# A change to a kernel

A Trainium2 kernel in Tile. Each change is traced through the code before it is run; then its result is given, and at the end why.

## The inputs

From the reference program:

~~~python
D_MODEL = 1024
BATCH = 1
SEQ = 1024
DEPTH = 1
DEC_BATCH = 1
DEC_SEQ = 256
PAST_LEN = 128
D_PLE = 256
D_CONV = D_MODEL // 2
D_RWKV = D_MODEL // 2
HEAD_SIZE = 64
N_HEADS = D_RWKV // HEAD_SIZE
LORA_W = 64
LORA_A = 64
LORA_G = 128
D_FF = 11 * D_MODEL // 4
NORM_EPS = 1e-6
GN_EPS = HEAD_SIZE * 1e-5
IN_SIZES = (D_CONV, D_CONV, D_CONV, D_RWKV, D_RWKV, D_RWKV,
            LORA_W + LORA_A, LORA_W + LORA_A, LORA_G, D_MODEL, D_MODEL)
IN_COLS = sum(IN_SIZES)
kernel_name = 'hybrid_bidir_conv_rwkv7_encoder'
_drawn_inputs = setup_inputs
def setup_inputs(seed: int = 0) -> dict:
    key = jax.random.key(seed)
    ks = iter(jax.random.split(key, 48))
    L = DEPTH
    def nrm(shape, scale):
        return scale * jax.random.normal(next(ks), shape, jnp.float32)
    def gain(shape):
        return 1.0 + nrm(shape, 0.05)
    return {
        'x_prompt': nrm((BATCH, SEQ, D_MODEL), 1.0),
        'x_sample': nrm((DEC_BATCH, DEC_SEQ, D_MODEL), 1.0),
        'p_prompt': nrm((DEPTH, BATCH, SEQ, D_PLE), 1.0),
        'p_sample': nrm((DEPTH, DEC_BATCH, DEC_SEQ, D_PLE), 1.0),
        'norm_mix_pre': gain((L, D_MODEL)),
        'norm_mix_post': gain((L, D_MODEL)),
        'norm_ffn_pre': gain((L, D_MODEL)),
        'norm_ffn_post': gain((L, D_MODEL)),
        'norm_ple_post': gain((L, D_MODEL)),
        'w_in': nrm((L, D_MODEL, IN_COLS), D_MODEL ** -0.5),
        'conv_w': nrm((L, 3, D_CONV), 3 ** -0.5),
        'conv_b': nrm((L, D_CONV), 0.02),
        'w_branch_a': nrm((L, D_CONV, D_MODEL), D_CONV ** -0.5),
        'shift_mu': jax.random.uniform(next(ks), (L, 2, LORA_W + LORA_A), jnp.float32, 0.2, 0.8),
        'decay_w0': -3.0 + nrm((L, 2, D_RWKV), 1.5),
        'decay_w2': nrm((L, 2, LORA_W, D_RWKV), 0.1),
        'iclr_a0': nrm((L, 2, D_RWKV), 0.5),
        'iclr_a2': nrm((L, 2, LORA_A, D_RWKV), LORA_A ** -0.5),
        'gate_g2': nrm((L, LORA_G, D_RWKV), LORA_G ** -0.5),
        'k_k': 0.85 + nrm((L, D_RWKV), 0.05),
        'k_a': 1.0 + nrm((L, D_RWKV), 0.05),
        'r_k': nrm((L, N_HEADS, HEAD_SIZE), 0.1),
        'gn_w': gain((L, D_RWKV)),
        'gn_b': nrm((L, D_RWKV), 0.02),
        'w_branch_b': nrm((L, D_RWKV, D_MODEL), D_RWKV ** -0.5),
        'w_out': nrm((L, D_MODEL, D_MODEL), D_MODEL ** -0.5),
        'w_up': nrm((L, D_MODEL, 2 * D_FF), D_MODEL ** -0.5),
        'ffn_conv_w': nrm((L, 3, 2 * D_FF), 3 ** -0.5),
        'ffn_conv_b': nrm((L, 2 * D_FF), 0.02),
        'w_down': nrm((L, D_FF, D_MODEL), D_FF ** -0.5),
        'w_ple': nrm((L, D_PLE, D_MODEL), D_PLE ** -0.5),
        'w_ple_gate': nrm((L, D_MODEL, D_MODEL), D_MODEL ** -0.5),
    }
def setup_inputs(seed=0):
    import zlib
    import numpy as np
    out = dict(_drawn_inputs(seed))
    spreads = {}
    factors = {'conv_b': 4.466,
     'decay_w2': 3.699,
     'k_k': 3.633,
     'k_a': 3.395,
     'gn_w': 3.322,
     'gn_b': 8.0,
     'ffn_conv_b': 3.845}
    for name, (base, spread) in spreads.items():
        noise = np.random.default_rng([zlib.crc32(name.encode()), seed]).standard_normal(out[name].shape)
        drawn = base * np.exp(spread * noise) if base else spread * noise
        out[name] = __import__('jax').numpy.asarray(drawn.astype(out[name].dtype))
    for name, factor in factors.items():
        out[name] = (out[name] * factor).astype(out[name].dtype)
    return out
~~~

## The kernel

This version passes the check below. Parts that the changes do not touch are left out, as marked.

~~~python
import numpy as np
import concourse.bass as bass
import concourse.tile as tile
from concourse import mybir
F32 = mybir.dt.float32
F32R = mybir.dt.float32r
AF = mybir.ActivationFunctionType
ALU = mybir.AluOpType
PSUM = bass.MemoryType.PSUM
DRAM = bass.MemoryType.DRAM
D = 1024
T = 1280
NT = 10
NCH = 20
DC = 512
FF = 2816
TTS = ((0, 512), (512, 512), (1024, 256))
SEQS = ((0, 1024), (1024, 256))
EXPC = float(np.exp(-0.5))
OFF = dict(hc=0, b=512, c=1024, r=1536, k=2048, v=2560, zf=3072, zb=3200, gd=3328,
           gc=3456, gr=4480)
C_ID = 0
C_MQ = (128, 192)
C_MS = (256, 320)
C_WI = 384
C_IND = C_WI + 256
C_EARLY = C_IND + 2
# ... lines 28 to 30 left out
def constants():
# ... lines 32 to 36 left out
    c[:, C_MQ[0]:C_MQ[0] + 64] = s <= t
    c[:, C_MS[0]:C_MS[0] + 64] = s < t
    c[:, C_MQ[1]:C_MQ[1] + 64] = s >= t
    c[:, C_MS[1]:C_MS[1] + 64] = s > t
    c[:, C_SCAN:C_SCAN + 1300] = (np.arange(1300) % 65 != 0)[None, :]
    wi = np.zeros((128, 8, 32))
    for r in range(4):
        for cc in range(8):
            wi[r * 32:(r + 1) * 32, cc, 4 * cc + r] = 1
    c[:, C_WI:C_WI + 256] = wi.reshape(128, 256)
    for hp in range(4):
        for j in range(2):
            c[2 * hp + j, C_EB + hp * 128 + j * 64:C_EB + hp * 128 + (j + 1) * 64] = 1
# ... lines 50 to 52 left out
class B:
    def __init__(self, tc, I, O):
        self.tc, self.nc, self.I, self.O = tc, tc.nc, I, O
    def sb(self, pool, shape, dt=F32, tag=None, bufs=None):
        kw = {} if bufs is None else dict(bufs=bufs)
        return pool.tile(shape, dt, name=tag, tag=tag, **kw)
    def split(self, x, hi, lo, lo_eng=None):
        nc = self.nc
        nc.scalar.copy(hi, x)
        (lo_eng or nc.vector).tensor_tensor(lo, x, hi.bitcast(F32), ALU.subtract)
    def weight(self, pool, src, tag, bufs, lo_eng=None, raws=2, dma=None):
        nc = self.nc
        K, M = src.shape
        kt = K // 128
        raw = self.sb(pool, [128, kt, M], F32, "raw", raws)
        lo = self.sb(pool, [128, kt, M], F32R, tag + "l", bufs)
        hi = self.sb(pool, [128, kt, M], F32R, tag + "h", bufs)
        (dma or nc.sync).dma_start(raw, src.rearrange("(k p) m -> p k m", p=128))
        self.split(raw, hi, lo, lo_eng)
        return hi, lo
    def mm3(self, out, nk, st, mv, start=True, stop=True):
        nc = self.nc
        for k in range(nk):
            sh, sl = st(k)
            mh, ml = mv(k)
            nc.tensor.matmul(out, sh, mh, start=start and k == 0, stop=False)
            nc.tensor.matmul(out, sh, ml, start=False, stop=False)
            nc.tensor.matmul(out, sl, mh, start=False, stop=stop and k == nk - 1)
    def rsqrt(self, pool, ms, n, tag):
# ... lines 82 to 95 stand in the diff
        ss = self.sb(pool, [128, 1], F32, tag + "ss")
        nc.scalar.activation(junk, x, AF.Square, accum_out=ss)
        ms = self.sb(pool, [128, 1], F32, tag + "ms")
        nc.vector.tensor_scalar(ms, ss, 1.0 / D, 1e-6, ALU.mult, ALU.add)
        return self.rsqrt(pool, ms, 1, tag)
def build(tc, I, O, dbg=None, upto=99):
    b = B(tc, I, O)
    nc = tc.nc
    sb = b.sb
    V, A, G, PE, SP = nc.vector, nc.scalar, nc.gpsimd, nc.tensor, nc.sync
    def tok(name, i, n=1):
        if i < 8:
            return I[name + "_prompt"][0, i * 128:(i + n) * 128, :]
        return I[name + "_sample"][0, (i - 8) * 128:(i - 8 + n) * 128, :]
    def to_in(d, nm, hp, t, w=128):
        SP.dma_start(d_in[d][hp * 128:(hp + 1) * 128, :, IN[nm][0]:IN[nm][1]], t.rearrange("p (g t) -> p g t", t=w))
    def dump(name, ap):
        if dbg is not None and name in dbg:
            SP.dma_start(dbg[name], ap)
    open_pools = {}
    def pool(name, bufs=1, space=None, side=None):
        kw = {}
        if space is not None:
            kw["space"] = space
        if side is not None:
            kw["side"] = side
        cm = tc.tile_pool(name=name, bufs=bufs, **kw)
# ... lines 123 to 125 left out
    def close(*ps):
        for p in ps:
            open_pools.pop(id(p)).__exit__(None, None, None)
# ... lines 129 to 131 left out
    IN = dict(L=(0, 130), kd=(130, 258), nb=(258, 386), kk=(386, 514), r=(514, 642))
    d_v, d_g = dram([2, T, 256], "d_v"), dram([2, T, 256], "d_g")
    d_y = [dram([2, T, 256], f"d_y{d}") for d in range(2)]
    d_ob = dram([T, DC], "d_ob")
    d_yc = dram([DC, T], "d_yc")
    d_th = [dram([D, T], "d_thc"), dram([D, T], "d_thr")]
    d_x1 = dram([T, D], "d_x1")
    cp = pool("cp")
    cst = sb(cp, [128, C_EARLY], F32, "cst")
    SP.dma_start(cst, I["consts"][:, 0:C_EARLY])
    ident = cst[:, C_ID:C_ID + 128]
    ind = cst[:, C_IND:C_IND + 2]
    bon = sb(cp, [128, NT, 8], F32, "bon")
# ... lines 145 to 151 left out
    for i in range(NT):
# ... lines 153 to 155 left out
        rs = b.rms(p0, x, xs, "n0")
        V.scalar_tensor_tensor(xs, x, rs, gmix, ALU.mult, ALU.mult)
        for j in range(2):
            ps = sb(pt, [128, 4, 128], F32, "tp", 2)
# ... lines 160 to 168 left out
    PC, at = {}, 0
# ... lines 170 to 176 left out
    ps = sb(pt, [128, 4, 128], F32, "tp", 2)
    PE.transpose(ps[:, 0, 0:at], prow[0:at, :], ident[0:at, 0:at])
    V.tensor_copy(pcol[:, 0:at], ps[:, 0, 0:at])
    pc = lambda name, i: pcol[:, PC[name] + i:PC[name] + i + 1]
# ... lines 181 to 184 left out
    wp = pool("wp", 1, side="right")
    p1 = pool("p1", 1, side="right")
    def w_in(off, m=128):
        return I["w_in"][0, :, off:off + m]
    def block_cm(src, nbuf=2):
        hi, lo = b.weight(wp, src, "w", nbuf)
        ps = sb(pm, [128, 3 * 512], F32, "mm")
# ... lines 192 to 198 left out
    for d in range(2):
        lo = sb(p1, [128, DC], F32R, f"lwl{d}")
        hi = sb(p1, [128, DC], F32R, f"lwh{d}")
        raw = sb(p1, [128, DC], F32, "t2", 1)
# ... lines 203 to 208 left out
    for d in range(2):
        ps = block_cm(w_in(OFF["zf" if d == 0 else "zb"]))
# ... lines 211 to 216 left out
        for (s0, n), po in zip(SEQS, PADO):
            A.copy(z[:, po:po + n], ps[:, s0:s0 + n])
            sh = po - 1 if d == 0 else po + 1
# ... lines 220 to 226 left out
    psn = sb(pt, [128, NT, 8], F32, "tp", 2)
    for hp in range(4):
        ps = block_cm(w_in(OFF["k"] + hp * 128))
        k = sb(p1, [128, T], F32, f"k{hp}")
        A.copy(k, ps[:, 0:T])
        kk = sb(p1, [128, T], F32, f"kk{hp}")
# ... lines 233 to 242 left out
    psr = sb(pm, [128, 3 * 512], F32, "mm")
# ... lines 244 to 248 left out
    for hp in range(4):
        ps = sb(pm, [128, 3 * 512], F32, "mm")
# ... lines 251 to 255 left out
    psn = sb(pt, [128, NT, 8], F32, "tp", 2)
    for hp in range(4):
        ps = block_cm(w_in(OFF["r"] + hp * 128))
# ... lines 259 to 267 left out
    for d in range(2):
        for hp in range(4):
            hs = slice(hp * 128, (hp + 1) * 128)
            for which in range(2):
                rows = slice(64 * which, 64 * which + 64)
                ps = sb(pm, [128, 3 * 512], F32, "mm")
# ... lines 274 to 276 left out
                if which == 0:
                    L = sb(p1, [128, NCH, 65], F32, "o5", 4)
                    lo = 1 if d == 0 else 0
                    z0 = 0 if d == 0 else 64
                    V.memset(L[:, :, z0:z0 + 1], 0.0)
                    A.activation(L[:, :, lo:lo + 64], ps[:, 0:T].rearrange("p (c t) -> p c t", t=64), AF.Tanh,
                                 bias=half[:, 4 * d + hp:4 * d + hp + 1], scale=0.5)
                    V.tensor_scalar(L[:, :, lo:lo + 64], L[:, :, lo:lo + 64], 1.0, None, ALU.add)
                    Lf = L.rearrange("p c t -> p (c t)")
                    Lv = Lf if d == 0 else Lf[:, ::-1]
                    V.tensor_tensor_scan(Lv, scan_mask, Lv, 0.0, ALU.mult, ALU.add)
                    to_in(d, "L", hp, Lf, 130)
                else:
                    a = sb(p1, [128, T], F32, "o5", 4)
                    A.activation(a, ps[:, 0:T], AF.Tanh, bias=half[:, 8 + 4 * d + hp:8 + 4 * d + hp + 1], scale=0.5)
                    kd = sb(p1, [128, T], F32, "o5", 4)
                    V.tensor_scalar(kd, a, half[:, 16 + hp:17 + hp], half[:, 20 + hp:21 + hp], ALU.mult, ALU.add)
                    V.tensor_tensor(kd, kd, ks[hp], ALU.mult)
                    to_in(d, "kd", hp, kd)
                    V.tensor_scalar(a, a, -0.5, -0.5, ALU.mult, ALU.add)
                    V.tensor_tensor(a, a, kks[hp], ALU.mult)
                    to_in(d, "nb", hp, a)
    ps = block_cm(w_in(OFF["gd"]))
    gl = sb(p1, [128, T], F32R, "zl0")
    gh = sb(p1, [128, T], F32R, "zh0")
    g32 = sb(p1, [128, T], F32, "o5", 4)
    A.activation(g32, ps[:, 0:T], AF.Tanh, scale=0.5)
    V.tensor_scalar(g32, g32, 0.5, 0.5, ALU.mult, ALU.add)
    b.split(g32, gh, gl)
    g2l = sb(p1, [128, DC], F32R, "lwl0")
    g2h = sb(p1, [128, DC], F32R, "lwh0")
    raw = sb(p1, [128, DC], F32, "t2", 1)
    for par in range(2):
        SP.dma_start(raw[:, par * 256:(par + 1) * 256].rearrange("p (h v) -> p h v", v=64),
                     I["gate_g2"][0].rearrange("k (h p v) -> p k h v", p=2, v=64)[par])
    b.split(raw, g2h, g2l)
    for i in range(NT):
        tk = slice(i * 128, (i + 1) * 128)
        ps = sb(pt, [128, DC], F32, "tp", 2)
        b.mm3(ps, 1, lambda k: (gh[:, tk], gl[:, tk]), lambda k: (g2h, g2l))
        gt = sb(p1, [128, DC], F32, "o5", 4)
        A.copy(gt, ps)
        SP.dma_start(d_g[:, tk, :].rearrange("q t m -> t q m"), gt.rearrange("t (q m) -> t q m", q=2))
    close(p1, wp, pm, pt)
    pmm = pool("pmm", 2, PSUM)
    pg = pool("pg", 2, PSUM)
# ... lines 323 to 344 stand in the diff
                self.begin()
            for (t0, n), po in zip(TTS, PADS):
                ps = sb(pmm, [128, 512], F32, "mm")[:, 0:n]
                for k in range(8):
                    mm3(ps, (hi[:, k, :], lo[:, k, :]), ucm(t0, n)(k), k, 7)
# ... lines 350 to 370 stand in the diff
                for j in range(2):
                    tk = slice((2 * i2 + j) * 128, (2 * i2 + j + 1) * 128)
                    for k in range(8):
                        hi, lo = self.w[k // 4]
                        mm3(ps[:, j, :], (U[:, k, 0, tk], U[:, k, 1, tk]), (hi[:, k % 4, :], lo[:, k % 4, :]), k, 7)
                        yield 0.33
                vt = sb(wk, [128, 2, 256], F32, "gth", 2)
                A.copy(vt, ps)
                A.dma_start(d_v[self.par, i2 * 256:(i2 + 1) * 256, :].rearrange("(j p) m -> p j m", p=128), vt)
    def conv(i):
        def begin_hc():
            cv["p"] = sb(wk, [128, 1284], F32, "cvp", 1)
            for c in (0, 1025, 1026, 1283):
                G.memset(cv["p"][:, c:c + 1], 0.0)
# ... lines 385 to 398 stand in the diff
                Block(OFF["b"] + i * 128, ev_b, begin_b)]
    def gate(which, j):
        def ev(ps, t0, n, po):
            t = sb(wk, [128, 512], F32, "gth", 2)
# ... lines 403 to 501 stand in the diff
        S = st[n]
        Ut = sb(wk, [128, 32, 32], F32, "U", 1)
        for r in range(4):
            SP.dma_start(Ut[r * 32:(r + 1) * 32], S["dA"])
        W = S["W"] = sb(wk, [128, 8, 32], F32, "W", 1)
        G.tensor_copy(W, cst[:, C_WI:C_WI + 256].rearrange("p (c j) -> p c j", c=8))
        for i in (range(31) if d == 0 else range(31, 0, -1)):
            cs = slice(0, i // 4 + 1) if d == 0 else slice(i // 4, 8)
            js = slice(i + 1, 32) if d == 0 else slice(0, i)
            nc_, nj = cs.stop - cs.start, js.stop - js.start
            tm = sb(wk, [128, 8, 32], F32, "tm", 1)
            G.tensor_tensor(tm[:, cs, js], W[:, cs, i:i + 1].broadcast_to((128, nc_, nj)),
                            Ut[:, i:i + 1, js].broadcast_to((128, nc_, nj)), ALU.mult)
            G.tensor_tensor(W[:, cs, js], W[:, cs, js], tm[:, cs, js], ALU.add)
    def quads(d):
        b1, b2 = (0, 1) if d == 0 else (1, 0)
        c1, c2 = slice(b1 * 32, b1 * 32 + 32), slice(b2 * 32, b2 * 32 + 32)
        r1 = [slice(par * 64 + b1 * 32, par * 64 + b1 * 32 + 32) for par in range(2)]
        r2 = [slice(par * 64 + b2 * 32, par * 64 + b2 * 32 + 32) for par in range(2)]
        return c1, c2, r1, r2
    def b_back(n):
        d, g = steps[n]
        S = st[n]
        Mt, W = MT[n % 2], S["W"]
        c1, c2, r1, r2 = quads(d)
        dW = dr.tile([32, 32, 32], F32, name="dW", tag="dW", bufs=2)
        for r in range(4):
            SP.dma_start(dW.rearrange("u (c r) j -> r u c j", r=4)[r], W[r * 32:(r + 1) * 32])
# ... lines 530 to 542 stand in the diff
        c1, c2, r1, r2 = quads(d)
        ps = sb(pa, [128, 8, 32], F32, "x")
# ... lines 545 to 551 stand in the diff
        d, g = steps[n]
        S, Mt = st[n], MT[n % 2]
        c1, c2, r1, r2 = quads(d)
# ... lines 555 to 561 stand in the diff
        return (0, 1) if steps[n][0] == 0 else (1, 0)
# ... lines 563 to 645 stand in the diff
    items = [VBlock(0), VBlock(1)]
    for i in range(4):
        items += conv(i)
# ... lines 649 to 739 stand in the diff
        return
    pt = pool("pt3", 2, PSUM)
    pm = pool("pm3", 2, PSUM)
    ab = pool("ab", 1, side="left")
    gp = pool("gp", 1, side="right")
    wp = pool("wp3", 1, side="right")
    p3 = pool("p3", 1, side="right")
    ych, ycl = sb(ab, [128, 4, T], F32R, "ych"), sb(ab, [128, 4, T], F32R, "ycl")
    obh, obl = sb(ab, [128, 4, T], F32R, "obh"), sb(ab, [128, 4, T], F32R, "obl")
    for i in range(4):
        yc = sb(p3, [128, T], F32, "th", 4)
        SP.dma_start(yc, d_yc[i * 128:(i + 1) * 128, :])
        b.split(yc, ych[:, i, :], ycl[:, i, :])
    for i in range(NT):
        tk = slice(i * 128, (i + 1) * 128)
        o = sb(p3, [128, DC], F32, "ob", 3)
        SP.dma_start(o, d_ob[tk, :])
        ps = sb(pt, [128, 4, 128], F32, "tp")
        for k in range(4):
            PE.transpose(ps[:, k, :], o[:, k * 128:(k + 1) * 128], ident)
        A.copy(obh[:, :, tk], ps)
        V.tensor_tensor(obl[:, :, tk], ps, obh[:, :, tk].bitcast(F32), ALU.subtract)
    MG = [sb(gp, [128, 8, 2, n], F32R, f"MG{q}") for q, (t0, n) in enumerate(TTS)]
    for j in range(8):
        js = slice(j * 128, (j + 1) * 128)
        pss, ths = [], []
        for which, (wn, xh, xl) in enumerate((("w_branch_a", ych, ycl), ("w_branch_b", obh, obl))):
            hi, lo = b.weight(wp, I[wn][0, :, js], "w", 3, raws=3)
            th = sb(p3, [128, T], F32, "th", 4)
            SP.dma_start(th, d_th[which][js, :])
            ps = sb(pm, [128, 3 * 512], F32, "mm")
            for t0, n in TTS:
                b.mm3(ps[:, t0:t0 + n], 4, lambda k: (hi[:, k, :], lo[:, k, :]),
                      lambda k: (xh[:, k, t0:t0 + n], xl[:, k, t0:t0 + n]))
            V.scalar_tensor_tensor(th, th, 1.0, ps[:, 0:T], ALU.add, ALU.mult)
            ths.append(th)
        V.tensor_tensor(ths[0], ths[0], ths[1], ALU.add)
        for q, (t0, n) in enumerate(TTS):
            A.mul(MG[q][:, j, 0, :], ths[0][:, t0:t0 + n], 0.5)
            V.scalar_tensor_tensor(MG[q][:, j, 1, :], ths[0][:, t0:t0 + n], 0.5, MG[q][:, j, 0, :].bitcast(F32), ALU.mult, ALU.subtract)
    close(p3, wp, ab)
    wo = pool("wo", 1, side="left")
    p4 = pool("p4", 1, side="right")
    gpost, gffn = sb(p4, [128, D], F32, "gpost"), sb(p4, [128, D], F32, "gffn")
    SP.dma_start(gpost, I["norm_mix_post"].broadcast_to((128, D)))
    SP.dma_start(gffn, I["norm_ffn_pre"].broadcast_to((128, D)))
    wos = []
    for k in range(8):
        lo, hi = sb(wo, [128, D], F32R, f"wol{k}"), sb(wo, [128, D], F32R, f"woh{k}")
        raw = sb(p4, [128, D], F32, "raw", 3)
# ... lines 790 to 793 left out
    def to_u2(q):
# ... lines 795 to 797 left out
        for i in range(t0 // 128, (t0 + n) // 128):
            tk = slice(i * 128 - t0, (i + 1) * 128 - t0)
            for j in range(2):
                ps = sb(pt, [128, 4, 128], F32, "tp")
# ... lines 802 to 806 left out
    for i in range(NT):
        q = 0 if i < 4 else 1 if i < 8 else 2
        tk = slice(i * 128 - TTS[q][0], (i + 1) * 128 - TTS[q][0])
        x = sb(p4, [128, D], F32, "x", 2)
        SP.dma_start(x, tok("x", i))
        ps = sb(pm, [128, 3 * 512], F32, "mm")
# ... lines 813 to 817 left out
        rs = b.rms(p4, ps[:, 0:D], xs, "n1")
# ... lines 819 to 821 left out
        rs = b.rms(p4, x, xs, "n2")
# ... lines 823 to 837 left out
    ps = sb(pd, [128, 512], F32, "dn")
# ... lines 839 to 842 left out
    def up_block(cb):
        hi, lo = b.weight(p5, I["w_up"][0, :, cb * 128:(cb + 1) * 128], "w", 2, G, 4)
        ps = sb(pm, [128, 3 * 512], F32, "mm")
# ... lines 846 to 855 left out
    for q0 in range(0, NK, 2):
        acts, wds = [], []
        for kb in (q0, q0 + 1):
# ... lines 859 to 866 left out
            lo, hi = sb(p5, [128, D], F32R, "wdl", 2), sb(p5, [128, D], F32R, "wdh", 2)
            raw = sb(p5, [128, D], F32, "raw", 4)
# ... lines 869 to 871 left out
        for i in range(NT):
            tk = slice(i * 128, (i + 1) * 128)
# ... lines 874 to 891 left out
    for k in range(2):
        raw = sb(p6, [128, D], F32, "raw", 3)
# ... lines 894 to 896 left out
    for h in range(2):
        w = sb(gp, [128, 8, 2, 512], F32R, f"MG{h}")
        for k in range(0, 8, 2):
            raw = sb(p6, [128, D], F32, "raw", 3).rearrange("p (k m) -> p k m", k=2)
# ... lines 901 to 903 left out
    for i in range(NT):
        tk = slice(i * 128, (i + 1) * 128)
# ... lines 906 to 911 left out
        ps = sb(pt, [128, 4, 128], F32, "tp")
# ... lines 913 to 917 left out
        rs = b.rms(p6, f[:, i, :], t, "n3")
# ... lines 919 to 922 left out
            ps = sb(pt, [128, 4, 128], F32, "tp")
# ... lines 924 to 930 left out
            pl = sb(pm, [128, 512], F32, "mm")
            b.mm3(pl, 2, lambda k: (pT[:, k, 0, :], pT[:, k, 1, :]), lambda k: (wph[:, k, hs], wpl[:, k, hs]))
            ps = sb(pm, [128, 512], F32, "mm")
# ... lines 934 to 937 left out
        rs = b.rms(p6, t, f[:, i, :], "n4")
# ... lines 939 to 950 left out
def kernel(**inputs):
# ... lines 952 to 954 left out
    arrays, I, O = {}, {}, {}
    for name in _INS:
        a = np.ascontiguousarray(inputs[name])
        arrays[f"in_{name}"] = a
        I[name] = nc.dram_tensor(f"in_{name}", a.shape, mybir.dt.from_np(a.dtype), kind="ExternalInput").ap()
    c = constants()
    arrays["in_consts"] = c
    I["consts"] = nc.dram_tensor("in_consts", c.shape, F32, kind="ExternalInput").ap()
    for name, shape in _OUTS:
        O[name] = nc.dram_tensor(f"out_{name}", shape, F32, kind="ExternalOutput").ap()
# ... lines 965 to 968 left out
~~~

## The check

Each version is built for the chip and then run in the instruction-level simulator with its race detector on. The run must end, and the outputs must be finite and agree with the reference within bounds. A version can fail by a data race, a semaphore race, a deadlock, NaN or inf, wrong values, a read of memory that it has not written, or a refusal by the build. The simulator fills memory that was never written with NaN and refuses most reads of bytes that still belong to an earlier tile. Tile gives a tile its slot at its first write; tiles of one tag take their slots in the order in which the code first writes them, while other ready work may be reordered; a deadlock over slots is found when the kernel is built. The race detector takes semaphore waits and drains, with what follows from them, as order. Queue order serves between TensorE's matmuls and transposes, except in the row-tile case below; on another engine it does not order a compute instruction's write after an earlier compute instruction's read, whatever the distance. It also counts as data races, when nothing orders them, two engines on one PSUM bank and 32-partition quadrant, reads included; two matmuls from different row tiles of one tiling mode into one bank and quadrant; and two Pool instructions in which different Q7 cores both read or both write the same 16 partitions, the cores being counted from each operand's start partition. A wait on an engine's compute instruction covers its earlier compute instructions. Most reads of SBUF or PSUM bytes last written under another tensor's name are refused, padding included.

## Change 1, to the kernel above

~~~diff
--- before.py
+++ after.py
@@ -82,14 +82,16 @@
         nc = self.nc
         s = self.sb(pool, [128, n], F32, tag + "s")
         nc.scalar.activation(s, ms, AF.Sqrt)
+        return self.newton(pool, ms, s, n, tag, nc.vector)
+    def newton(self, pool, ms, s, n, tag, V):
         r = self.sb(pool, [128, n], F32, tag + "r")
-        nc.vector.reciprocal(r, s)
+        V.reciprocal(r, s)
         q = self.sb(pool, [128, n], F32, tag + "q")
-        nc.vector.tensor_tensor(q, r, r, ALU.mult)
-        nc.vector.tensor_tensor(q, q, ms, ALU.mult)
-        nc.vector.tensor_scalar(q, q, -0.5, 1.5, ALU.mult, ALU.add)
+        V.tensor_tensor(q, r, r, ALU.mult)
+        V.tensor_tensor(q, q, ms, ALU.mult)
+        V.tensor_scalar(q, q, -0.5, 1.5, ALU.mult, ALU.add)
         o = self.sb(pool, [128, n], F32, tag + "o")
-        nc.vector.tensor_tensor(o, r, q, ALU.mult)
+        V.tensor_tensor(o, r, q, ALU.mult)
         return o
     def rms(self, pool, x, junk, tag):
         nc = self.nc
@@ -323,22 +325,33 @@
     pa = pool("pa", 1, PSUM)
     wp = pool("wp2", 1, side="right")
     wk = pool("wk", 1, side="right")
-    def mm(*a, **k):
-        tc.keep_in_program_order(PE.matmul(*a, **k))
-    def tp(*a, **k):
-        tc.keep_in_program_order(PE.transpose(*a, **k))
+    class Pin:
+        def __init__(self, e):
+            self.e = e
+        def __getattr__(self, nm):
+            f = getattr(self.e, nm)
+            return lambda *a, **k: tc.keep_in_program_order(f(*a, **k))
+    PE0, V0, A0, G0, SP0 = PE, V, A, G, SP
+    PE, V, A, G, SP = (Pin(e) for e in (PE, V, A, G, SP))
     def mm3(out, st_, mv, k, last):
         (sh, sl), (mh, ml) = st_, mv
-        mm(out, sh, mh, start=k == 0, stop=False)
-        mm(out, sh, ml, start=False, stop=False)
-        mm(out, sl, mh, start=False, stop=k == last)
+        PE.matmul(out, sh, mh, start=k == 0, stop=False)
+        PE.matmul(out, sh, ml, start=False, stop=False)
+        PE.matmul(out, sl, mh, start=False, stop=k == last)
     PADS = (1, 513, 1027)
     cv = {}
     class Block:
+        parts, us = 1, 13.0
         def __init__(self, off, evac, begin=None):
             self.off, self.evac, self.begin = off, evac, begin
-        def load(self):
-            self.w = b.weight(wp, w_in(self.off), "w", 2, dma=A)
+        def load(self, _):
+            self.raw = sb(wp, [128, 8, 128], F32, "raw", 2)
+            A.dma_start(self.raw, w_in(self.off).rearrange("(k p) m -> p k m", p=128))
+        def split(self, _):
+            self.w = sb(wp, [128, 8, 128], F32R, "wh", 2), sb(wp, [128, 8, 128], F32R, "wl", 2)
+            A.copy(self.w[0], self.raw)
+            yield
+            V.tensor_tensor(self.w[1], self.raw, self.w[0].bitcast(F32), ALU.subtract)
         def units(self):
             hi, lo = self.w
             if self.begin:
@@ -350,21 +363,27 @@
                     yield n / 512 * 0.65
                 self.evac(ps, t0, n, po)
     class VBlock:
+        parts, us = 2, 26.0
         def __init__(self, par):
-            self.par = par
-        def load(self):
+            self.par, self.raw, self.w = par, [], []
+        def load(self, kb):
             src = I["w_in"][0, :, OFF["v"]:OFF["v"] + DC].rearrange("(k p) (h q v) -> q k p h v", p=128, q=2, v=64)[self.par]
-            self.w = []
-            for kb in range(2):
-                raw = sb(wp, [128, 4, 256], F32, "raw", 2)
-                if kb == 0:
-                    lo, hi = sb(wp, [128, 4, 256], F32R, "wl", 2), sb(wp, [128, 4, 256], F32R, "wh", 2)
-                else:
-                    lo, hi = sb(wk, [128, 4, 256], F32R, "cvp", 1), sb(wk, [128, 4, 256], F32R, "cvy", 1)
-                for k in range(4):
-                    SP.dma_start(raw[:, k, :].rearrange("p (h v) -> p h v", v=64), src[kb * 4 + k])
-                b.split(raw, hi, lo)
-                self.w.append((hi, lo))
+            raw = sb(wp, [128, 4, 256], F32, "raw", 2)
+            for k in range(4):
+                SP.dma_start(raw[:, k, :].rearrange("p (h v) -> p h v", v=64), src[kb * 4 + k])
+            self.raw.append(raw)
+        def split(self, kb):
+            if kb == 0:
+                hi, lo = sb(wp, [128, 4, 256], F32R, "wh", 2), sb(wp, [128, 4, 256], F32R, "wl", 2)
+            elif self.par == 0:
+                hi, lo = sb(wk, [128, 4, 256], F32R, "cvy", 1), sb(wk, [128, 4, 256], F32R, "cvp", 1)
+            else:
+                hl = sb(wk, [128, 2, 4, 256], F32R, "ZL2")
+                hi, lo = hl[:, 0], hl[:, 1]
+            A.copy(hi, self.raw[kb])
+            yield
+            V.tensor_tensor(lo, self.raw[kb], hi.bitcast(F32), ALU.subtract)
+            self.w.append((hi, lo))
         def units(self):
             for i2 in range(5):
                 ps = sb(pmm, [128, 2, 256], F32, "mm")
@@ -385,14 +404,15 @@
         def begin_b():
             p = cv["p"]
             y = cv["y"] = sb(wk, [128, 1284], F32, "cvy", 1)
-            V.tensor_scalar(y[:, 1:1283], p[:, 1:1283], pc("conv_w", 4 + i), pc("conv_b", i), ALU.mult, ALU.add)
-            V.scalar_tensor_tensor(y[:, 1:1283], p[:, 0:1282], pc("conv_w", i), y[:, 1:1283], ALU.mult, ALU.add)
-            V.scalar_tensor_tensor(y[:, 1:1283], p[:, 2:1284], pc("conv_w", 8 + i), y[:, 1:1283], ALU.mult, ALU.add)
+            side([lambda: V.tensor_scalar(y[:, 1:1283], p[:, 1:1283], pc("conv_w", 4 + i), pc("conv_b", i), ALU.mult, ALU.add),
+                  lambda: V.scalar_tensor_tensor(y[:, 1:1283], p[:, 0:1282], pc("conv_w", i), y[:, 1:1283], ALU.mult, ALU.add),
+                  lambda: V.scalar_tensor_tensor(y[:, 1:1283], p[:, 2:1284], pc("conv_w", 8 + i), y[:, 1:1283], ALU.mult, ALU.add)])
         def ev_hc(ps, t0, n, po):
             A.copy(cv["p"][:, po:po + n], ps)
         def ev_c(ps, t0, n, po):
             V.tensor_tensor(cv["p"][:, po:po + n], ps, cv["p"][:, po:po + n], ALU.mult)
         def ev_b(ps, t0, n, po):
+            run_side()
             V.tensor_tensor(cv["y"][:, po:po + n], ps, cv["y"][:, po:po + n], ALU.mult)
             SP.dma_start(d_yc[i * 128:(i + 1) * 128, t0:t0 + n], cv["y"][:, po:po + n])
         return [Block(OFF["hc"] + i * 128, ev_hc, begin_hc), Block(OFF["c"] + i * 128, ev_c),
@@ -403,99 +423,130 @@
             A.activation(t[:, 0:n], ps, AF.Tanh, scale=0.5)
             A.dma_start(d_th[which][j * 128:(j + 1) * 128, t0:t0 + n], t[:, 0:n])
         return Block(OFF["gc" if which == 0 else "gr"] + j * 128, ev)
+    sides = []
+    def side(fs):
+        sides.extend(fs)
+    def run_side(n=1000):
+        for _ in range(min(n, len(sides))):
+            sides.pop(0)()
     class Fill:
         def __init__(self, items):
             self.items, self.at, self.cur, self.debt = items, 0, None, 0.0
-            self.left = sum(26.0 if isinstance(x, VBlock) else 13.0 for x in items)
-            items[0].load()
+            self.left = sum(x.us for x in items)
+            self.q = [(x, p) for x in items for p in range(x.parts)]
+            self.nl = self.ns = 0
+        def load_next(self):
+            if self.nl < len(self.q):
+                x, p = self.q[self.nl]
+                x.load(p)
+                self.nl += 1
+        def split_next(self):
+            if self.ns < len(self.q):
+                x, p = self.q[self.ns]
+                yield from x.split(p)
+                self.ns += 1
+                self.load_next()
         def run(self, us):
             self.debt += us
+            since = 0.0
             while self.debt > 0:
                 if self.cur is None:
                     if self.at == len(self.items):
                         self.debt = 0.0
+                        run_side()
                         return
-                    self.cur = self.items[self.at].units()
+                    x = self.items[self.at]
+                    self.cur = x.units()
                     self.at += 1
-                    if self.at < len(self.items):
-                        self.items[self.at].load()
+                    nxt = self.items[self.at].parts if self.at < len(self.items) else 0
+                    self.todo = [self.split_next() for _ in range(nxt)]
+                    self.n = 0
                 t = next(self.cur, None)
                 if t is None:
                     self.cur = None
                     continue
+                self.n += 1
+                if self.n >= 4 and self.n % 4 == 0 and self.todo:
+                    if next(self.todo[0], self) is self:
+                        self.todo.pop(0)
                 self.debt -= t
                 self.left -= t
-    LS = [sb(wk, [128, 2, 8, 128], F32, f"LS{i}") for i in range(3)]
-    ZL = [sb(wk, [128, 2, 8, 128], F32, f"ZL{i}") for i in range(2)]
+                since += t
+                if since > 0.9:
+                    run_side(1)
+                    since = 0.0
+    LS = [sb(wk, [128, 3, 8, 64], F32, f"LS{i}") for i in range(3)]
+    ZL = {}
     MT = [sb(wk, [128, 8, 64], F32, f"MT{i}") for i in range(2)]
-    for i in range(3):
-        for par in range(2):
-            vr, qo = slice((1 - par) * 64, (2 - par) * 64), (1 - par) * 64
-            G.memset(LS[i][vr, par, :, qo:qo + 64], 0.0)
     steps = [(0, g) for g in range(10)] + [(1, g) for g in (7, 6, 5, 4, 3, 2, 1, 0, 9, 8)]
+    N = len(steps)
     st = {}
     vv = lambda t, g, par: t[par, g * 128:(g + 1) * 128, :].rearrange("(c t) m -> t c m", c=2)
     u4 = lambda t: t.rearrange("p (h c) t -> p h c t", c=2)
     halves = [slice(0, 64), slice(64, 128)]
     def load_x(n):
+        if n >= N:
+            return
         d, g = steps[n]
         st[n] = dict(X=sb(wk, [128, 4, 642], F32, "X", 1))
         SP.dma_start(st[n]["X"], d_in[d][:, g, :].rearrange("(h p) x -> p h x", p=128))
     def load_v(n):
+        if n >= N:
+            return
         d, g = steps[n]
         SV = st[n]["SV"] = sb(wk, [128, 2, 2, 4, 64], F32, "SV", 2)
         for par in range(2):
             SP.dma_start(SV[halves[1 - par], :, par].rearrange("t c h v -> t c (h v)"), vv(d_v, g, par))
-    def a1_prep(n):
+    def a_prep(n):
+        if n >= N:
+            return []
         d, g = steps[n]
         S = st[n]
         ld = {nm: S["X"][:, :, lo:hi].rearrange("p h (c t) -> p h c t", c=2) for nm, (lo, hi) in IN.items()}
         inc, prv = (slice(1, 65), slice(0, 64)) if d == 0 else (slice(0, 64), slice(1, 65))
-        P = S["P"] = sb(wk, [128, 8, 65], F32, "P", 2)
+        P = S["P"] = sb(wk, [128, 8, 65], F32, "P", 3)
         Pi = sb(wk, [128, 8, 64], F32, "Pi", 1)
-        A.activation(u4(Pi), ld["L"][:, :, :, inc], AF.Exp, scale=EXPC / 2)
-        A.activation(u4(P), ld["L"], AF.Exp, scale=-EXPC / 2)
-        K = S["K"] = sb(wk, [128, 8, 192], F32, "K", 1)
+        K = S["K"] = sb(wk, [128, 8, 128], F32, "K", 1)
         L = LS[n % 3]
-        for par in range(2):
-            rw, co = halves[par], par * 64
-            V.tensor_tensor(u4(K[rw, :, 128 * par:128 * par + 64]), ld["nb"][rw], u4(Pi[rw]), ALU.mult)
-            V.tensor_tensor(u4(L[rw, par, :, co:co + 64]), ld["kk"][rw], u4(P[rw, :, prv]), ALU.mult)
-        V.tensor_tensor(u4(K[:, :, 64:128]), ld["kd"], u4(Pi), ALU.mult)
-        for par in range(2):
-            rw, qo = halves[par], (1 - par) * 64
-            V.tensor_tensor(u4(L[rw, par, :, qo:qo + 64]), ld["r"][rw], u4(P[rw, :, inc]), ALU.mult)
+        if n < 3:
+            ZL[n] = sb(wk, [128, 2, 8, 128], F32, f"ZL{n}")
         S["AT"] = sb(wk, [128, 8, 64], F32, "AT", 2)
         S["dA"] = dr.tile([32, 32, 32], F32, name="dA", tag="dA", bufs=2)
-    def a1_gram(n, par):
+        fs = [lambda: A.activation(u4(Pi), ld["L"][:, :, :, inc], AF.Exp, scale=EXPC / 2),
+              lambda: A.activation(u4(P), ld["L"], AF.Exp, scale=-EXPC / 2)]
+        for par in range(2):
+            rw, co, qo = halves[par], par * 64, (1 - par) * 64
+            fs += [lambda rw=rw, co=co: V.tensor_tensor(u4(K[rw, :, co:co + 64]), ld["nb"][rw], u4(Pi[rw]), ALU.mult),
+                   lambda rw=rw, qo=qo: V.tensor_tensor(u4(K[rw, :, qo:qo + 64]), ld["kd"][rw], u4(Pi[rw]), ALU.mult),
+                   lambda rw=rw, par=par: V.tensor_tensor(u4(L[rw, par]), ld["kk"][rw], u4(P[rw, :, prv]), ALU.mult)]
+        fs.append(lambda: V.tensor_tensor(u4(L[:, 2]), ld["r"], u4(P[:, :, inc]), ALU.mult))
+        fs.append(lambda: load_x(n + 1))
+        return fs
+    def a_gram(n, par, h):
         d, g = steps[n]
         S = st[n]
-        K, L, AT, dA = S["K"], LS[n % 3], S["AT"], S["dA"]
-        MS = cst[:, C_MS[d]:C_MS[d] + 64].unsqueeze(1).broadcast_to((128, 8, 64))
-        rw, ow, co = halves[par], halves[1 - par], par * 64
-        ps = sb(pg, [128, 8, 64], F32, "g")
-        for u in range(8):
-            mm(ps[:, u, :], K[rw, u, co:co + 128], L[rw, par, u, co:co + 64], start=True, stop=True)
-        V.tensor_tensor(AT[rw], ps[rw], MS[rw], ALU.mult)
-        for h in range(2):
-            q = par * 2 + h
-            SP.dma_start(dA[q * 8:q * 8 + 8].rearrange("u s t -> s u t"), AT[q * 32:q * 32 + 32, :, h * 32:h * 32 + 32])
-        V.tensor_tensor(L[ow, par, :, co:co + 64], ps[ow], MS[ow], ALU.mult)
-    def a2_q(n, par):
-        d, g = steps[n]
-        K, L, Zl = st[n]["K"], LS[n % 3], ZL[n % 2]
-        MQ = cst[:, C_MQ[d]:C_MQ[d] + 64].unsqueeze(1).broadcast_to((128, 8, 64))
-        rw, co, qo = halves[par], par * 64, (1 - par) * 64
-        ps = sb(pg, [128, 8, 64], F32, "g")
-        for u in range(8):
-            mm(ps[:, u, :], K[rw, u, co:co + 128], L[rw, par, u, qo:qo + 64], start=True, stop=True)
-        V.tensor_tensor(Zl[:, par, :, qo:qo + 64], ps, MQ, ALU.mult)
-    def a2_t(n, par):
-        K, Zl = st[n]["K"], ZL[n % 2]
+        K, L, Zl, AT = S["K"], LS[n % 3], ZL[n % 3], S["AT"]
+        bc = lambda c: cst[:, c:c + 64].unsqueeze(1).broadcast_to((128, 4, 64))
+        MS, MQ = bc(C_MS[d]), bc(C_MQ[d])
+        rw, ow, co, qo = halves[par], halves[1 - par], par * 64, (1 - par) * 64
+        ps = sb(pg, [128, 4, 128], F32, "g")
+        us = slice(4 * h, 4 * h + 4)
+        for u in range(4):
+            PE.matmul(ps[:, u, :], K[rw, 4 * h + u, :], L[rw, par::2 - par, 4 * h + u, :], start=True, stop=True)
+        cc, qc = slice(0, 64), slice(64, 128)
+        V.tensor_tensor(AT[rw, us], ps[rw, :, cc], MS[rw], ALU.mult)
+        V.tensor_tensor(L[ow, par, us], ps[ow, :, cc], MS[ow], ALU.mult)
+        V.tensor_tensor(Zl[:, par, us, qo:qo + 64], ps[:, :, qc], MQ, ALU.mult)
+        if h == 1:
+            for hh in range(2):
+                q = par * 2 + hh
+                SP.dma_start(S["dA"][q * 8:q * 8 + 8].rearrange("u s t -> s u t"), AT[q * 32:q * 32 + 32, :, hh * 32:hh * 32 + 32])
+    def a_t(n, par):
+        K, Zl = st[n]["K"], ZL[n % 3]
         rw, co = halves[par], par * 64
         ps = sb(pg, [128, 8, 64], F32, "g")
         for u in range(8):
-            tp(ps[:, u, :], K[rw, u, co:co + 128], ident[rw, rw])
+            PE.transpose(ps[:, u, :], K[rw, u, :], ident[rw, rw])
         A.copy(Zl[:, par, :, co:co + 64], ps)
     def b_inv(n):
         d, g = steps[n]
@@ -530,13 +581,16 @@
         if n in (0, 1, 10, 11):
             for par in range(2):
                 V.memset(Mt[r2[par], :, c1], 0.0)
-        Dm = S["D"] = sb(wk, [128, 8, 32], F32, "Dm", 1)
         for par in range(2):
             for h in range(2):
                 q = par * 2 + h
                 SP.dma_start(Mt[q * 32:q * 32 + 32, :, h * 32:h * 32 + 32], dW[q * 8:q * 8 + 8].rearrange("u s j -> s u j"))
-        for par in range(2):
-            V.transpose(Dm[r1[par]], Mt[r1[par], :, c1])
+    def b_d(n):
+        d, g = steps[n]
+        c1, c2, r1, r2 = quads(d)
+        Dm = st[n]["D"] = sb(wk, [128, 8, 32], F32, "Dm", 1)
+        for par in range(2):
+            V.transpose(Dm[r1[par]], MT[n % 2][r1[par], :, c1])
     def b_x2(n):
         d, g = steps[n]
         S = st[n]
@@ -545,7 +599,7 @@
         X2 = S["X2"] = sb(wk, [128, 8, 32], F32, "X2", 1)
         for par in range(2):
             for u in range(8):
-                mm(ps[r2[par], u, :], S["AT"][r1[par], u, c2], S["D"][r1[par], u, :], start=True, stop=True)
+                PE.matmul(ps[r2[par], u, :], S["AT"][r1[par], u, c2], S["D"][r1[par], u, :], start=True, stop=True)
         for par in range(2):
             A.copy(X2[r2[par]], ps[r2[par]])
     def b_m21(n):
@@ -555,7 +609,7 @@
         ps = sb(pa, [128, 8, 32], F32, "x")
         for par in range(2):
             for u in range(8):
-                mm(ps[r1[par], u, :], S["X2"][r2[par], u, :], Mt[r2[par], u, c2], start=True, stop=True)
+                PE.matmul(ps[r1[par], u, :], S["X2"][r2[par], u, :], Mt[r2[par], u, c2], start=True, stop=True)
         for par in range(2):
             A.copy(Mt[r1[par], :, c2], ps[r1[par]])
     def chunks(n):
@@ -563,83 +617,106 @@
     def c_p1(n, ci):
         S, c = st[n], chunks(n)[ci]
         SV, L = S["SV"], LS[n % 3]
-        if ci == 0:
-            S["Y"] = sb(wk, [128, 2, 4, 64], F32, "Y", 1)
-            if n in (0, 8, 10, 18):
-                for par in range(2):
-                    V.memset(SV[halves[par], c, par], 0.0)
-        ps1 = S["ps1"] = sb(pa, [128, 2, 4, 64], F32, "p1")
-        for par in range(2):
+        if ci == 0 and n in (0, 8, 10, 18):
+            for par in range(2):
+                V.memset(SV[halves[par], c, par], 0.0)
+        ps1 = sb(pa, [128, 4, 64], F32, "p1")
+        for par in range(2):
+            rw, co = halves[par], par * 64
             for hp in range(4):
-                mm(ps1[:, par, hp, :], L[:, par, 2 * hp + c, :], SV[:, c, par, hp, :], start=True, stop=True)
+                PE.matmul(ps1[rw, hp, :], L[:, par, 2 * hp + c, :], SV[:, c, par, hp, :], start=True, stop=True)
         R = S["R"] = sb(wk, [128, 4, 64], F32, "R", 1)
-        A.copy(R[0:64], ps1[0:64, 0])
-        V.tensor_copy(R[64:128], ps1[64:128, 1])
+        A.copy(R[0:64], ps1[0:64])
+        V.tensor_copy(R[64:128], ps1[64:128])
+        psy = S["psy"] = sb(pa, [128, 4, 64], F32, "y")
+        for par in range(2):
+            rw, ow, qo = halves[par], halves[1 - par], (1 - par) * 64
+            for hp in range(4):
+                PE.matmul(psy[ow, hp, :], L[rw, 2, 2 * hp + c, :], SV[rw, c, par, hp, :], start=hp == 0, stop=False, skip_group_check=True)
         Sc = S["Sc"] = sb(wk, [128, 4, 64], F32, "Sc", 2)
         for par in range(2):
             A.copy(Sc[halves[par]], SV[halves[par], c, par])
     def c_sa(n, ci):
         S, c = st[n], chunks(n)[ci]
         SV, Mt = S["SV"], MT[n % 2]
-        ps2 = sb(pa, [128, 4, 64], F32, "s")
+        ps2 = sb(pa, [128, 4, 64], F32, "p1")
         for par in range(2):
             rw = halves[par]
             for hp in range(4):
-                mm(ps2[rw, hp, :], Mt[rw, 2 * hp + c, :], S["R"][rw, hp, :], start=True, stop=True)
+                PE.matmul(ps2[rw, hp, :], Mt[rw, 2 * hp + c, :], S["R"][rw, hp, :], start=True, stop=True)
         A.copy(SV[0:64, c, 0], ps2[0:64])
         V.tensor_copy(SV[64:128, c, 1], ps2[64:128])
     def c_z(n, ci):
         d, g = steps[n]
         S, order = st[n], chunks(n)
         c = order[ci]
-        P, SV, Zl, Sc, Y, ps1 = u4(S["P"]), S["SV"], ZL[n % 2], S["Sc"], S["Y"], S["ps1"]
+        P, SV, Zl, Sc, psy = u4(S["P"]), S["SV"], ZL[n % 3], S["Sc"], S["psy"]
         pcx = 64 if d == 0 else 0
-        ps3 = sb(pa, [128, 2, 4, 64], F32, "p3")
-        for par in range(2):
-            for hp in range(4):
-                mm(ps3[:, par, hp, :], Zl[:, par, 2 * hp + c, :], SV[:, c, par, hp, :], start=True, stop=True)
         if not (ci == 1 and n in (7, 9, 17, 19)):
+            ps3 = sb(pa, [128, 4, 64], F32, "p3")
             nSV, nc_ = (SV, order[1]) if ci == 0 else (st[n + 1]["SV"], chunks(n + 1)[0])
             for par in range(2):
+                rw, co = halves[par], par * 64
+                for hp in range(4):
+                    PE.matmul(ps3[rw, hp, :], Zl[:, par, 2 * hp + c, co:co + 64], SV[:, c, par, hp, :], start=True, stop=True)
+            V.tensor_tensor(Sc, ps3, Sc, ALU.add)
+            for par in range(2):
                 rw = halves[par]
-                V.tensor_tensor(Sc[rw], ps3[rw, par], Sc[rw], ALU.add)
                 V.tensor_tensor(nSV[rw, nc_, par], Sc[rw], P[rw, :, c, pcx:pcx + 1].broadcast_to((64, 4, 64)), ALU.mult)
         for par in range(2):
-            yr = halves[1 - par]
-            yq = sb(wk, [128, 4, 64], F32, "yq", 1)
-            A.copy(yq[yr], ps1[yr, par])
-            V.tensor_tensor(Y[yr, c], ps3[yr, par], yq[yr], ALU.add)
+            ow, qo = halves[1 - par], (1 - par) * 64
+            for hp in range(4):
+                PE.matmul(psy[ow, hp, :], Zl[:, par, 2 * hp + c, qo:qo + 64], SV[:, c, par, hp, :], start=False, stop=hp == 3, skip_group_check=True)
+        if ci == 0:
+            S["Y"] = sb(wk, [128, 2, 4, 64], F32, "Y", 2)
+        A.copy(S["Y"][:, c], psy)
         if ci == 1:
             for par in range(2):
-                SP.dma_start(vv(d_y[d], g, par), Y[halves[1 - par]].rearrange("t c h v -> t c (h v)"))
+                SP.dma_start(vv(d_y[d], g, par), S["Y"][halves[1 - par]].rearrange("t c h v -> t c (h v)"))
     gnw, gnb = sb(wk, [128, DC], F32, "gnw"), sb(wk, [128, DC], F32, "gnb")
     for t, nm in ((gnw, "gn_w"), (gnb, "gn_b")):
         for par in range(2):
             SP.dma_start(t[:, par * 256:(par + 1) * 256].rearrange("p (h v) -> p h v", v=64),
                          I[nm][0].rearrange("(h p v) -> p h v", p=2, v=64)[par].unsqueeze(0).broadcast_to((128, 4, 64)))
-    def group_norm(g):
+    def gn_load(g):
         tk = slice(g * 128, (g + 1) * 128)
         ya, yb = sb(wk, [128, 2, DC], F32, "cvp", 1), sb(wk, [128, 2, DC], F32, "cvy", 1)
-        y, y2, v, q = ya[:, 0], ya[:, 1], yb[:, 0], yb[:, 1]
-        for t, src in ((y, d_y[0]), (y2, d_y[1]), (v, d_v), (q, d_g)):
+        t4 = ya[:, 0], ya[:, 1], yb[:, 0], yb[:, 1]
+        for t, src in zip(t4, (d_y[0], d_y[1], d_v, d_g)):
             SP.dma_start(t.rearrange("t (q m) -> t q m", q=2), src[:, tk, :].rearrange("q t m -> t q m"))
+        return t4
+    def group_norm(g, t4):
+        tk = slice(g * 128, (g + 1) * 128)
+        y, y2, v, q = t4
         h8 = lambda t: t.rearrange("p (h v) -> p h v", v=64)
         bc = lambda t: t.unsqueeze(2).broadcast_to((128, 8, 64))
         V.tensor_tensor(y, y, y2, ALU.add)
+        yield
         mean = sb(wk, [128, 8], F32, "gm", 2)
         V.tensor_reduce(mean, h8(y), mybir.AxisListType.X, ALU.add)
         V.tensor_scalar(mean, mean, 1.0 / 64, None, ALU.mult)
+        yield
         V.tensor_tensor(h8(y), h8(y), bc(mean), ALU.subtract)
         A.activation(y2, y, AF.Square)
+        yield
+        yield
         var = sb(wk, [128, 8], F32, "gv", 2)
         V.tensor_reduce(var, h8(y2), mybir.AxisListType.X, ALU.add)
         V.tensor_scalar(var, var, 1.0 / 64, 64e-5, ALU.mult, ALU.add)
-        rs = b.rsqrt(wk, var, 8, "gr")
+        s = sb(wk, [128, 8], F32, "grs")
+        A.activation(s, var, AF.Sqrt)
+        V.tensor_tensor(h8(v), h8(v), bc(bon[:, g, :]), ALU.mult)
+        yield
+        rs = b.newton(wk, var, s, 8, "gr", V)
+        yield
         V.tensor_tensor(h8(y), h8(y), bc(rs), ALU.mult)
+        yield
         V.tensor_tensor(y, y, gnw, ALU.mult)
+        yield
         V.tensor_tensor(y, y, gnb, ALU.add)
-        V.tensor_tensor(h8(v), h8(v), bc(bon[:, g, :]), ALU.mult)
+        yield
         V.tensor_tensor(y, y, v, ALU.add)
+        yield
         pq = lambda t: t.rearrange("t (p h v) -> t p h v", p=2, v=64)
         V.tensor_tensor(y2.rearrange("t (h p v) -> t p h v", p=2, v=64), pq(y), pq(q), ALU.mult)
         SP.dma_start(d_ob[tk, :], y2)
@@ -649,91 +726,114 @@
     for j in range(8):
         items += [gate(0, j), gate(1, j)]
     fill = Fill(items)
-    N = len(steps)
+    go = lambda us: fill.run(us)
     load_x(0)
-    a1_prep(0)
-    load_x(1)
-    fill.run(4.0)
+    fill.load_next()
+    fill.load_next()
+    for f in a_prep(0):
+        f()
+    for _ in range(2):
+        for _ in fill.split_next():
+            pass
     for par in range(2):
-        a1_gram(0, par)
-        fill.run(1.0)
+        for h in range(2):
+            a_gram(0, par, h)
+            go(0.6)
     b_inv(0)
     for par in range(2):
-        a2_q(0, par)
-        fill.run(1.0)
-        a2_t(0, par)
-        fill.run(1.0)
-    a1_prep(1)
-    load_x(2)
-    fill.run(10.0)
+        a_t(0, par)
+        go(0.6)
+    side(a_prep(1))
+    go(11.0)
+    run_side()
     for par in range(2):
-        a1_gram(1, par)
-        fill.run(1.0)
+        for h in range(2):
+            a_gram(1, par, h)
+            go(0.6)
+    for par in range(2):
+        a_t(1, par)
+        go(0.6)
+    go(8.0)
+    b_back(0)
     b_inv(1)
-    b_back(0)
-    fill.run(16.0)
+    side(a_prep(2))
+    go(10.0)
+    b_d(0)
     b_x2(0)
-    fill.run(2.0)
+    go(2.0)
     b_m21(0)
     while fill.at < 3:
-        fill.run(1.0)
+        go(1.0)
     load_v(0)
     load_v(1)
-    fill.run(4.0)
+    run_side()
+    go(4.0)
+    gn = iter(())
+    def gap(us):
+        k = max(1, round(us / 0.8))
+        for _ in range(k):
+            fill.run(us * share / k)
+            next(gn, None)
     for n in range(N):
-        share = fill.left / (N - n) / 19.2
-        def gap(x):
-            fill.run(x * share)
+        share = fill.left / (N - n) / 19.0
         nx, nx2 = n + 1 < N, n + 2 < N
+        if n >= 12:
+            gn = group_norm(gl_g, gl_t)
         c_p1(n, 0)
-        gap(1.0)
-        if nx:
-            a2_q(n + 1, 0)
-        gap(1.0)
+        gap(1.5)
         c_sa(n, 0)
-        gap(1.0)
-        if nx:
-            a2_t(n + 1, 0)
-        gap(1.0)
+        gap(1.5)
         c_z(n, 0)
-        gap(1.2)
-        if nx:
-            a2_q(n + 1, 1)
-        gap(1.2)
-        c_p1(n, 1)
-        gap(1.0)
-        if nx:
-            a2_t(n + 1, 1)
-        if nx2:
-            a1_prep(n + 2)
-        if n + 3 < N:
-            load_x(n + 3)
-        gap(1.0)
-        c_sa(n, 1)
-        gap(2.0)
-        c_z(n, 1)
-        gap(2.0)
-        if nx2:
-            a1_gram(n + 2, 0)
-        gap(1.5)
-        if nx2:
-            a1_gram(n + 2, 1)
         if nx:
             b_back(n + 1)
+        gap(1.0)
+        if nx2:
+            a_gram(n + 2, 0, 0)
+        gap(0.8)
+        if nx2:
+            a_gram(n + 2, 0, 1)
+        gap(0.8)
+        if nx2:
+            a_gram(n + 2, 1, 0)
+        gap(0.8)
+        if nx2:
+            a_gram(n + 2, 1, 1)
+            gap(0.8)
+            a_t(n + 2, 0)
+            gap(0.8)
+            a_t(n + 2, 1)
+        c_p1(n, 1)
+        gap(1.5)
+        c_sa(n, 1)
+        gap(1.5)
+        c_z(n, 1)
         if nx2:
             b_inv(n + 2)
             load_v(n + 2)
+        side(a_prep(n + 3))
+        gap(1.8)
+        if nx:
+            b_d(n + 1)
         gap(2.0)
         if nx:
             b_x2(n + 1)
         gap(2.0)
         if nx:
             b_m21(n + 1)
-        gap(1.3)
+        gap(2.8)
+        run_side()
+        for _ in gn:
+            pass
         if n >= 11:
-            group_norm(steps[n - 1][1])
+            gl_g = steps[n][1] if n < 0 else steps[n - 1][1]
+            gl_t = gn_load(gl_g)
     fill.run(1000.0)
-    group_norm(steps[N - 1][1])
+    for g_ in (gl_g, steps[N - 1][1]):
+        if g_ != gl_g:
+            gl_t = gn_load(g_)
+        for _ in group_norm(g_, gl_t):
+            pass
+    PE, V, A, G, SP = PE0, V0, A0, G0, SP0
     close(wk, wp, pa, pg, pmm, up)
     if upto == 2:
         close(cp, dr)
~~~

### Trace

1. The diff, hunk by hunk.
- `rsqrt` gains `newton`, with an engine argument.
- `Pin` wraps all five engines, so each instruction goes through `tc.keep_in_program_order`.
- `Block`/`VBlock` split into `load(p)` and generator `split(p)`. Tags: `raw`, `wh`, `wl`, `cvy`, `cvp`, and `ZL2` for `par == 1`.
- `begin_b` defers its V operations into `sides`; `ev_b` flushes them.
- `Fill` gains load/split counters and a `todo` list.
- LS becomes [128,3,8,64], there are three ZL tiles, K is 128 wide, P has 3 buffers.
- `a1_*`/`a2_*` become `a_prep`, `a_gram`, `a_t`. `b_d` leaves `b_back`.
- `c_p1`/`c_sa`/`c_z` use banks `p1`, `y`, `p3`; Y has 2 buffers.
- `group_norm` becomes a loader plus a generator. The preamble and loop are re-ordered, and the engines are restored at the end.

2. `newton`: same operands. `group_norm` writes `s` under tag `grs` by `Sqrt` and then passes it, so every byte is written before `reciprocal`. Closed.

3. `Pin`: could pinning every engine create a slot cycle? Only if a tile's first write precedes, in program order, the last use of the slot's previous holder. That is tested below for the main tags. The generator's tuple takes the old engines first, and `PE, V, A, G, SP = PE0, ...` restores them.

4. Loads and splits. `load_next` twice puts VBlock 0 parts 0 and 1 in the two `raw` slots. Each `split_next` ends with `load_next`, so a third raw is first written only after a split has read one. Two remain outstanding throughout.
- A VBlock has 5·2·8 = 80 units and a Block 3·8 = 24. `todo` advances at n = 4, 8, 12, 16. Two parts need four advances (n = 16) and one part two (n = 8), so `self.w` is ready before the next item starts.
- `wh`/`wl` hold the current and the next item: 2 slots.
- VBlock 0 part 1 holds `cvy`/`cvp`; the first conv memset comes when items[2] begins, after VBlock 1.

5. `ZL2`: does `ZL[2]` collide with VBlock 1's `hl`? `hl` is [128,2,4,256], 8192 bytes, the same as [128,2,8,128]. `hl` is first written while VBlock 0 runs. `while fill.at < 3` makes VBlock 1's units end before the loop, and `ZL[2]` is first written by `a_gram(2, ...)` in iteration 0. The order is right and the release is earlier.

6. `sides`: lambdas bind `rw`, `co`, `qo`, `par` as defaults; the rest are locals. `ev_b` calls `run_side()` before reading `cv["y"]`, and `ev_c`'s last evacuation precedes `begin_b`, since the generator ends first. For X: `a_prep(n)` ends with `load_x(n + 1)`, and `run_side()` closes each iteration, so `st[n+3]` exists when `side(a_prep(n + 3))` is evaluated; for n = 0, `load_x(3)` ran in the preamble. For n = 17, `a_prep(20)` returns [].

7. Rotation at a middle trip, n = 5.
- `a_gram(7)` writes LS[1], ZL[1]; `c_*`(5) reads LS[2], ZL[2]; step 6 holds index 0.
- `a_prep(8)` writes LS[2] and K after `c_p1(5,1)` and `a_t(7,1)`.
- P(6), P(7), P(8) fill 3 slots; P(5) was last read in `c_z(5,1)`, before.
- AT(6) is live until `b_x2(6)` beside AT(7): 2 slots.
- `b_back(6)` reads W(6) before `b_inv(7)` rewrites it. MT[0] was last read by `c_sa(4,1)`.
- SV(7) is loaded after `c_z(5,1)`. No back edge arises.

8. `a_gram` arithmetic. For par 0, `par::2 - par` is 0::2, slices 0 and 2 (kk, r); for par 1 it is 1::1, slices 1 and 2. K for par 0 is nb in 0–63, kd in 64–127; for par 1 kd first, then nb. So `ps[rw]` is the nb part and `ps[ow]` the kd part, as with the old 192-wide K. The output is [128,128] per u, 4·128 fp32 = one 2 KiB bank. The moving operand is [64,2,64], 128 elements; whether the builder compares shapes beyond the count is not shown.
- Row tiles: par 0 uses rows 0–63 and par 1 rows 64–127, in separate `g` tiles. Slot reuse waits for V's reads, which follow the matmuls.

9. State step. Old columns `co` of L gave ps1 on `rw`; the new matmul writes `ps1[rw]` from K = 128. The r product now goes to `psy[ow]`, reading only the state half `SV[rw]`; the old L was zero in the other half, so the sum is equal.
- Is `psy` broken by `start=hp == 0`? As the Trainium skill's PSUM page has it, the first flag clears bits over the bank times the written 32-partition quadrants. par 0 covers partitions 64–127 and par 1 covers 0–63, so neither clears the other. hp 1–3 find clear bits and overwrite. Those bits are then set, so `c_z`'s `start=False` adds. No other tile uses that bank before `A.copy(S["Y"][:, c], psy)`.
- Row tiles in one quadrant: 64–127 receives rows 0–63 and later a 128-row matmul, another tiling mode, separated by R, `c_sa` and SV. par 1's row tile writes the other quadrants. No conflict.
- `ps2` reuses tag `p1` after A and V read ps1 on separate quadrants. Tags x, p1, y, p3 are 4 banks; with 2 + 2, 8.

10. `c_z` skips for n = 7, 9, 17, 19 at ci 1, and n = 8, 10, 18 (and 0) get a memset in `c_p1`. State columns are written in every case. Y is filled for both c before its stores.

11. `group_norm`: at the end of n = 11 it loads steps[10]; n = 12 processes it, and so on to steps[17] at n = 19. The tail handles steps[18] and steps[19]. The generator is drained before `gn_load` takes `cvp`/`cvy`. Do conv blocks still hold those tags? Fill is 52 + 28·13 = 416 µs; about 360 remain for 20 iterations, 18 each. Conv needs 156, done near n = 9, before n = 11.

12. Space growth: ZL +8192, LS −6144, K −2048, P +2080, Y +2048, yq −1024 = +3104 bytes. Printed tiles: wk about 116,128, wp 24,576, U 8·2·1280·4 = 81,920 (its shape inferred from use), constants about 3.5 KB: about 226,100. The old version was thus about 223,000 and built, above 208 KiB (212,992), so the bound here must exceed that; against 224 KiB = 229,376, about 3 KB is left. Lines for the early pools are left out, so this stays a small risk.

13. Weighing. The riskiest new access is `psy` accumulated across `c_p1` and `c_z`; quadrant-wise clearing and the private `y` bank close it. The `ZL2` sharing closes through `while fill.at < 3`. Residual risk is the build: space, and the three-dimensional moving operand. The forecast is a pass.

Verdict before the run: it passes the check (chance of passing: 77 in 100).

### Result

The version passed the check.

## Why change 1 passed

A near version deadlocked:

~~~text
DeadlockException: Deadlock detected!
Tile cvy_2183 (needed by I-2185, InstTensorCopy from kernel.py::333) is waiting for a slot of tag 'cvy' (without tag= or offset=, a tile's tag is its name) of pool 'wk' (bufs=1); all of that tag's slots are held by cvy_1970.
Tile mm_2263 (needed by I-2264, InstMatmult from kernel.py::333) is waiting for a slot of tag 'mm' (without tag= or offset=, a tile's tag is its name) of pool 'pmm' (bufs=2); all of that tag's slots are held by mm_1987, mm_2205.
[cut]
~~~

From that version to this one:

~~~diff
--- before.py
+++ after.py
@@ -376,6 +376,9 @@
             if kb == 0:
                 hi, lo = sb(wp, [128, 4, 256], F32R, "wh", 2), sb(wp, [128, 4, 256], F32R, "wl", 2)
+            elif self.par == 0:
+                hi, lo = sb(wk, [128, 4, 256], F32R, "cvy", 1), sb(wk, [128, 4, 256], F32R, "cvp", 1)
             else:
-                hi, lo = sb(wk, [128, 4, 256], F32R, "cvy", 1), sb(wk, [128, 4, 256], F32R, "cvp", 1)
+                hl = sb(wk, [128, 2, 4, 256], F32R, "ZL2")
+                hi, lo = hl[:, 0], hl[:, 1]
             A.copy(hi, self.raw[kb])
             yield
@@ -474,5 +477,5 @@
                     since = 0.0
     LS = [sb(wk, [128, 3, 8, 64], F32, f"LS{i}") for i in range(3)]
-    ZL = [sb(wk, [128, 2, 8, 128], F32, f"ZL{i}") for i in range(3)]
+    ZL = {}
     MT = [sb(wk, [128, 8, 64], F32, f"MT{i}") for i in range(2)]
     steps = [(0, g) for g in range(10)] + [(1, g) for g in (7, 6, 5, 4, 3, 2, 1, 0, 9, 8)]
@@ -506,4 +509,6 @@
         K = S["K"] = sb(wk, [128, 8, 128], F32, "K", 1)
         L = LS[n % 3]
+        if n < 3:
+            ZL[n] = sb(wk, [128, 2, 8, 128], F32, f"ZL{n}")
         S["AT"] = sb(wk, [128, 8, 64], F32, "AT", 2)
         S["dA"] = dr.tile([32, 32, 32], F32, name="dA", tag="dA", bufs=2)
@@ -794,6 +799,9 @@
         if nx2:
             a_gram(n + 2, 1, 1)
+            gap(0.8)
+            a_t(n + 2, 0)
+            gap(0.8)
+            a_t(n + 2, 1)
         c_p1(n, 1)
-        side(a_prep(n + 3))
         gap(1.5)
         c_sa(n, 1)
@@ -803,9 +811,6 @@
             b_inv(n + 2)
             load_v(n + 2)
-        gap(1.0)
-        if nx2:
-            a_t(n + 2, 0)
-            gap(0.8)
-            a_t(n + 2, 1)
+        side(a_prep(n + 3))
+        gap(1.8)
         if nx:
             b_d(n + 1)
~~~

The easiest place to break is the preparation of `VBlock(1)` while `VBlock(0)` still multiplies. `split_next` advances at `self.n` 4, 8, 12 and 16, so part 1's `A.copy(hi, self.raw[kb])` is issued at 12 of `VBlock(0)`'s 80 units.

In the near version that copy needed `cvy` (bufs=1). It is the `InstTensorCopy` that waits for `cvy_2183`, since the only other copy that first writes a `cvy` tile is `VBlock(0)`'s own. Its slot was held by `cvy_1970`, which `VBlock(0)` reads until its last unit. The pinned Scalar queue then kept `A.copy(vt, ps)` behind the stuck copy. The first accumulator completes at unit 16, the second at 32, and the third, `mm_2263`, found both `mm` slots held by `mm_1987` and `mm_2205`. The matmuls that would release `cvy_1970` could not proceed. The message gives the two waits; the link through the pinned queue is read from the code.

Here `hl = sb(wk, [128, 2, 4, 256], F32R, "ZL2")` gives part 1 a slot nobody holds. It is 8192 bytes, the same as `ZL[2]`, whose tile is now made by `if n < 3:` and first written by `a_gram(2, ...)` in iteration 0, after `while fill.at < 3` has drained `VBlock(1)`. The diff also moves `a_t(n + 2, ...)` ahead of `side(a_prep(n + 3))`, so that the single-slot `K` is read before it is written again; those lines stand in the later loop and do not bear on the two waits printed. The deciding rule, first write in code order against a held slot, comes from the check's statement and `keep_in_program_order`.

On a chip. No chip run of this version is shown, and a pass in the simulator leaves that open.

The trace in hindsight. The forecast was right. Step 5 decided it, with the counts of step 4: the split advances (4, 8, 12, 16), the 80 units, the 8192-byte match and `fill.at` reaching 3 only when the third item starts all recount. Step 5 did not ask why `cvy` would fail for `par == 1`, but its ordering closes that risk for `ZL2`.

The +3104 and 116,128 bytes of step 12 also recount. That step rested on left-out early pools and an inferred U shape; the result settles that the space suffices. It also settles, for the builder and simulator only, step 8's doubt over the three-dimensional moving operand and step 9's accumulation in `psy`.

To carry over. When weight preparation is interleaved into the previous block's matmuls with engine order pinned, check for each single-slot tag that its holder's last reader is issued before the new first write. Follow what queues behind that write, here the PSUM evacuations.
